# A change to a kernel

A Trainium2 kernel in raw Bass. Each change is traced through the code before it is run; then its result is given, and at the end why.

## The inputs

From the reference program:

~~~python
D_MODEL = 1024
BATCH = 1
SEQ = 256
DEPTH = 4
CHUNK = 64
N_MIXERS = 3
NORM_EPS = 1e-6
N_SUBLAYER_NORMS = 6
HG_EXPAND = 128
HG_HEADS = D_MODEL // HG_EXPAND
HG_F_DIM = HG_HEADS * HG_EXPAND
HG_V_DIM = D_MODEL // HG_HEADS
HG_BLOCK = 16
HG_MID = HG_BLOCK // 2
DA_HEAD_DIM = 64
DA_HEADS = D_MODEL // (2 * DA_HEAD_DIM)
DA_Q_BLOCK = 128
POOL_WINDOWS = (2, 4, 8, 16)
POOL_GROUPS = len(POOL_WINDOWS)
POOL_GROUP_DIM = D_MODEL // POOL_GROUPS
D_FF = 2816
N_A = (DEPTH + 2) // 3
N_B = (DEPTH + 1) // 3
N_C = DEPTH // 3
DEPTH_2 = 2
N_HYB = (DEPTH_2 + 1) // 2
N_REC = DEPTH_2 // 2
CONV_K = 4
D_SSM = D_MODEL
SSM_HEAD_DIM = 64
SSM_HEADS = D_SSM // SSM_HEAD_DIM
SSM_GROUPS = 2
SSM_STATE = 128
SSM_CONV_DIM = D_SSM + 2 * SSM_GROUPS * SSM_STATE
SSD_CHUNK = 128
FOX_HEAD_DIM = 128
FOX_HEADS = 8
D_FOX = FOX_HEADS * FOX_HEAD_DIM
Q_BLOCK = 128
HYB_IN = D_SSM + SSM_CONV_DIM + SSM_HEADS + 3 * D_FOX + FOX_HEADS
D_RNN = D_MODEL
RNN_BLOCKS = 8
RG_LRU_C = 8.0
def setup_inputs(seed=0):
    out = dict(first_inputs(seed))
    for name, value in second_inputs(seed + 1).items():
        if name != "x":
            out[name + "_2"] = value
    return out
def setup_inputs(seed=0):
    import zlib
    import numpy as np
    out = dict(_drawn_inputs(seed))
    spreads = {}
    factors = {'ssm_conv_b_2': 5.172,
     'ssm_d_2': 2.833,
     'ssm_norm_g_2': 10.138,
     'rec_b_a_2': 46.761,
     'rec_b_x_2': 21.878,
     'fox_b_f_2': 2.829}
    for name, (base, spread) in spreads.items():
        noise = np.random.default_rng([zlib.crc32(name.encode()), seed]).standard_normal(out[name].shape)
        drawn = base * np.exp(spread * noise) if base else spread * noise
        out[name] = __import__('jax').numpy.asarray(drawn.astype(out[name].dtype))
    for name, factor in factors.items():
        out[name] = (out[name] * factor).astype(out[name].dtype)
    return out
~~~

## The kernel

This version passes the check below. Parts that the changes do not touch are left out, as marked.

~~~python
import math
from contextlib import ExitStack
import numpy as np
import concourse.bass as bass
import concourse.mybir as mybir
from concourse.alu_op_type import AluOpType as ALU
F32 = mybir.dt.float32
F32R = mybir.dt.float32r
I32 = mybir.dt.int32
ACT = mybir.ActivationFunctionType
AX_X = mybir.AxisListType.X
P = 128
T = 256
TT = T // P
D = 1024
KD = D // P
FF = 2816
KF = FF // P
PC = 256
KH = KF // 2
EPS = 1e-6
SSM_H = 16
# ... lines 23 to 25 left out
VEC_GAIN1, VEC_GAIN2 = 0, 24
VEC_LB = 36
VEC_POOL_SCALE, VEC_SSM_NORM = 40, 41
VEC_REC_CONV_W, VEC_REC_CONV_B, VEC_REC_BA, VEC_REC_BX, VEC_REC_LAM = 42, 46, 47, 48, 49
VEC_SSM_CONV_X, VEC_SSM_CONV_BX = 50, 54
# ... lines 31 to 115 stand in the diff
    for n, s in enumerate(subs):
        s["n"], s["fill"] = n, fills
        fills += {FFN: 1, HYB: 1, HGRN: 2, DIFF: 2, POOL: 2, REC: 2}[s["kind"]]
        s["ls0"], s["it"], s["seconds"] = log1ps, hgrns, seconds
        seconds += s["kind"] in (POOL, REC)
        log1ps += s["kind"] in (HYB, REC)
        hgrns += s["kind"] == HGRN
        if s["kind"] == FFN:
            s["ffn"] = ffns
            ffns += 1
        for seg in s["segs"]:
            seg.g0 = panels
            panels += 2 * seg.bodies
            flat.append(seg)
            if seg.role == "down":
                seg.d0 = downs
                downs += seg.bodies
    for seg, nxt in zip(flat, flat[1:] + [None]):
        seg.next = nxt
    ctx = ExitStack()
    with ctx:
        def sb(name, shape, dt=F32):
            return ctx.enter_context(nc.sbuf_tensor(name, shape, dt))
        sems = {}
        def sem(name):
            if name not in sems:
                sems[name] = ctx.enter_context(nc.semaphore(name))
            return sems[name]
        raw = sb("raw", [P, 2, KH * PC])
        whi = sb("whi", [P, 2, KH * PC], F32R)
        wlo = sb("wlo", [P, 2, KH * PC], F32R)
# ... lines 147 to 157 left out
        vec = sb("vec", [P, KD, NVEC])
        ones = sb("ones", [P, P])
        ident = sb("ident", [P, P])
# ... lines 161 to 163 left out
        small = sb("small", [P, 8])
        lbw = sb("lbw", [P, KD, 6])
        rec_col = sb("rec_col", [P, 6, KD])
        dist = sb("dist", [P, TT, T])
# ... lines 168 to 172 left out
        steps = sb("steps", [P, 16])
# ... lines 174 to 176 left out
        mix = sb("mix", [P, MB, KD, T])
# ... lines 178 to 181 left out
        pp = ctx.enter_context(nc.psum_tensor("pp", [P, 4, 2 * T], F32))
        pm = ctx.enter_context(nc.psum_tensor("pm", [P, 4, 2 * T], F32))
# ... lines 184 to 188 left out
        def two(buf):
            return buf.rearrange("p (a t) -> p a t", a=2)
        def seg_loop(eng, seg, body, peel_first=False, unroll=False):
# ... lines 192 to 197 left out
            first = 1 if peel_first else 0
# ... lines 199 to 212 left out
        def fill_hi(act, fill, src, gain=None):
# ... lines 214 to 221 left out
        def fill_lo(dve, fill, src, gain=None):
# ... lines 223 to 244 left out
        def flat2(buf):
            return buf.rearrange("p k t -> p (k t)")
        def tok(buf):
            return flat2(buf).rearrange("p (a d) -> p a d", a=TT)
        def hi_of_second(act, s, pair, src):
            q = slice(2 * pair, 2 * pair + 2)
            act.wait_ge(sem("second_ready"), 4 * s["seconds"] + SECOND_ORDER[s["kind"]].index(pair) + 1)
            nc.scalar.activation(xs2[:, q, 0:T], src[:, q, :], ACT.Copy).then_inc(sem("second_hi"), 1)
        def lo_of_second(dve, s, pair, src):
            q = slice(2 * pair, 2 * pair + 2)
            dve.wait_ge(sem("second_hi"), 4 * s["seconds"] + SECOND_ORDER[s["kind"]].index(pair) + 1)
# ... lines 256 to 262 left out
        def act_rec(act, s, read_out, split, rstd):
# ... lines 264 to 275 left out
            for n, (slot, k0, dst) in enumerate(REC_QUARTERS):
# ... lines 277 to 280 left out
                half = slice(4 * slot, 4 * slot + 4)
# ... lines 282 to 299 left out
            for half in range(2):
                act.wait_ge(sem("rec_one_minus_a2"), half + 1)
# ... lines 302 to 305 left out
            for half in range(2):
                act.wait_ge(sem("rec_gated"), half + 1)
# ... lines 308 to 311 left out
        def dve_rec(dve, s, read_out, split):
            v, seg = nc.vector, s["segs"][1]
            def hook(p):
# ... lines 315 to 317 left out
                if p < 4:
                    dve_conv(dve, R_CONV, R_X, (2 * p, 2 * p + 1), VEC_REC_CONV_W, VEC_REC_CONV_B)
                    v.memset(small[:, 1:2], 0.0).then_inc(sem("second_ready"), 1)
# ... lines 321 to 337 left out
            for n, (slot, k0, dst) in enumerate(REC_QUARTERS):
# ... lines 339 to 342 left out
                half = slice(4 * slot, 4 * slot + 4)
# ... lines 344 to 354 left out
            def gates(p):
# ... lines 356 to 362 left out
                if p == 1:
                    v.memset(small[:, 2:3], 0.0).then_inc(sem("rec_gates"), 1)
            read_out(s["segs"][2], s, lambda p: R_GATE[:, 4 + 2 * p:6 + 2 * p, :], hook=gates)
            v.memset(R_A[:, :, 0:1], 0.0)
            for half, q in enumerate(halves):
                dve.wait_ge(sem("rec_sqrt"), half + 1)
# ... lines 369 to 394 left out
        def dve_conv(dve, dst, src, tiles, w_row, b_row, vec_tile=lambda k: k):
# ... lines 396 to 435 left out
        def dve_pool(dve, s, read_out, split):
# ... lines 437 to 447 left out
            def means(p):
                dve.drain()
                g, q, src = 3 - p, pool_tiles(p), P_U
                for n in range(g + 1):
# ... lines 452 to 455 left out
                    src = dst
# ... lines 457 to 463 left out
            for slot in range(2):
                dve.wait_ge(sem("corr_copied"), seg.g0 + slot + 1)
                q = slice(4 * slot, 4 * slot + 4)
                v.tensor_tensor(P_OUT[:, q, :], (pp, pm)[slot][:, :, 0:T], P_CORR[:, q, :], ALU.add).then_inc(sem("panel_out"), 1)
# ... lines 468 to 523 left out
        def pe_at_step(pe, s, groups):
            n0, dg, mm = 0, P // groups, nc.tensor.matmul
            def step(name, j):
# ... lines 527 to 536 left out
                elif name.startswith("scores"):
# ... lines 538 to 540 left out
                    for g in range(groups):
                        rows = slice(g * dg, (g + 1) * dg)
# ... lines 543 to 645 left out
        def act_diff(act, s, read_out, split, rstd):
            step = act_at_step(act, s, 2, DA_SCALE)
            def hook(p):
                if p == 0:
                    act.wait_ge(sem("diff_lambda_sums"), 1)
                    nc.scalar.activation(small[:, 2:4], small[:, 0:2], ACT.Exp).then_inc(sem("diff_lambda_exp"), 1)
# ... lines 652 to 659 left out
        def dve_diff(dve, s, read_out, split):
# ... lines 661 to 664 left out
            def hook(p):
                if p == 0:
# ... lines 667 to 672 left out
                    v.tensor_reduce(small[:, 0:2], product, AX_X, ALU.add).then_inc(sem("diff_lambda_sums"), 1)
# ... lines 674 to 708 left out
        def hg_dst(p):
            kind, j = hg_panel(p)
# ... lines 711 to 802 left out
        def dve_hgrn(dve, s, read_out, split):
            v = nc.vector
            it, n0 = s["it"], 4 * s["it"]
            if s["layer"] > 0:
                rows = vec[:, :, VEC_LB:VEC_LB + 4]
# ... lines 808 to 821 left out
            def step(name, j):
                n = n0 + j + 1
                f, b, d, q, k = (hg(x, j) for x in ("f", "b", "d", "q", "k"))
                heads = slice(2 * j, 2 * j + 2)
# ... lines 826 to 874 left out
                elif name == "mask":
# ... lines 876 to 881 left out
                    v.memset(small[:, 0:1], 0.0).then_inc(sem("hgrn_masked"), 1)
# ... lines 883 to 907 left out
            v.memset(small[:, 1:2], 0.0).then_inc(sem("hgrn_gates"), 1)
# ... lines 909 to 1030 left out
        def act_hyb(act, s, read_out, split, rstd):
            e_buf, w_buf, _, ln_buf = H_LOG1P
            def step(name):
                if name == "exp":
                    act.wait_ge(sem("log1p_negabs"), s["ls0"] + 1)
                    nc.scalar.activation(e_buf, e_buf, ACT.Exp).then_inc(sem("log1p_exp"), 1)
                    nc.scalar.activation(small[:, 0:1], vec[:, 0, VEC_A_LOG:VEC_A_LOG + 1], ACT.Exp).then_inc(sem("hyb_a"), 1)
# ... lines 1038 to 1075 left out
            for it in range(SSM_H):
# ... lines 1077 to 1080 left out
                nc.scalar.activation(fox_turned(it)[:, 0:nk], pp[:, 2, 0:nk], ACT.Copy).then_inc(sem("fox_wT"), 1)
# ... lines 1082 to 1099 left out
        def dve_hyb(dve, s, read_out, split):
# ... lines 1101 to 1103 left out
            def step(name):
# ... lines 1105 to 1135 left out
                elif name.startswith("conv"):
# ... lines 1137 to 1141 left out
                    v.memset(small[:, 1:2], 0.0).then_inc(sem("hyb_conv"), 1)
# ... lines 1143 to 1148 left out
                elif name in ("x0", "x1"):
                    t = int(name[-1])
                    for half in range(2):
                        dve.wait_ge(sem("x_tokens"), 2 * t + half + 1)
# ... lines 1153 to 1174 left out
            v.memset(small[:, 2:3], 0.0).then_inc(sem("hyb_values"), 1)
# ... lines 1176 to 1199 left out
            def take(hd):
                dve.wait_ge(sem("fox_out"), 2 * hd + 2)
                v.tensor_copy(y[:, hd, :], pp[:, hd % 2, 0:T]).then_inc(sem("fox_out_read"), 1)
# ... lines 1203 to 1239 left out
        def pe_hyb(pe, s, products, last_products, out_products, first_of, keep_clock):
# ... lines 1241 to 1244 left out
            def turn(src, dst, signal):
                for b in range(4):
                    t, half = b // 2, b % 2
# ... lines 1248 to 1290 left out
            def scores(it):
# ... lines 1292 to 1296 left out
                mm(pm[:, it % 2, 0:nk], ident[:, FOX_ROW + hd:FOX_ROW + hd + 1].to_broadcast([P, P]), H_CUM[:, 0:nk],
                   start=False, stop=True).then_inc(sem("fox_scores"), 1)
            def sums_on_all(hd):
                if hd:
                    pe.wait_ge(sem("seg_log"), hd)
                mm(pm[:, 2, 0:T], ident[:, hd:hd + 1].to_broadcast([P, P]), H_ACS, start=True, stop=True
# ... lines 1303 to 1306 left out
            for it in range(SSM_H):
                if it < SSM_H - 1:
# ... lines 1309 to 1311 left out
                for k in range(it % 2 + 1):
                    e = nc.tensor.transpose(pp[:, 2, k * P:(k + 1) * P], fox_weights(it)[:, k * P:(k + 1) * P], ident[:, :])
# ... lines 1314 to 1318 left out
                for c in range(TT):
                    e = mm(seg_bank(it // 2)[r:r + SSM_HD, c * P:(c + 1) * P], tok(H_X)[:, c, it * SSM_HD:(it + 1) * SSM_HD],
# ... lines 1321 to 1326 left out
                for k in range(qt + 1):
                    e = mm(pp[:, hd % 2, qt * P:(qt + 1) * P], tok(H_VT)[:, k, hd * P:(hd + 1) * P],
                           fox_turned(it)[:, k * P:(k + 1) * P], start=(k == 0), stop=(k == qt))
                e.then_inc(sem("fox_out"), 1)
            pe.wait_ge(sem("fox_scores_read"), SSM_H)
# ... lines 1332 to 1336 left out
            keep_clock(16, 1)
            last_products(s, hs, x_wait=(sem("cat_lo"), 3), second_half=KD)
        ACT_MIX = {HGRN: act_hgrn, DIFF: act_diff, POOL: act_pool, HYB: act_hyb, REC: act_rec}
        DVE_MIX = {HGRN: dve_hgrn, DIFF: dve_diff, POOL: dve_pool, HYB: dve_hyb, REC: dve_rec}
        PE_MIX = {HGRN: pe_hgrn, DIFF: pe_diff, POOL: pe_pool, HYB: pe_hyb, REC: pe_rec}
# ... lines 1342 to 1379 stand in the diff
            for seg in flat:
                start = int(seg.g0 == 0)
                if seg.bodies - start == 1:
                    load(seg, start, 0, seg.g0 + 2 * start)
                    load(seg, start, 1, seg.g0 + 2 * start + 1)
                elif seg.role == "heads":
                    for i in range(start, seg.bodies):
                        for slot in range(2):
                            load(seg, i, slot, 2 * i + slot + seg.g0)
                elif seg.bodies > start:
# ... lines 1390 to 1403 stand in the diff
            pool.memset(causal[:, :, :], 0.0)
            odd = sibling[:, :].rearrange("p (m e t) -> p m e t", e=2, t=HGB)
            pool.memset(odd[:, :, 0, :], 0.0)
            pool.memset(odd[:, :, 1, :], 1.0)
            pool.iota(mix[:, 2, 0:2, :].bitcast(I32), pattern=[[P, TT], [-1, T]], base=0, channel_multiplier=1)
            pool.iota(mix[:, 2, 2, 0:16].bitcast(I32), pattern=[[1, 16]], base=1, channel_multiplier=0)
            pool.memset(eps[:, :], EPS)
            pool.memset(ident[:, :], 0.0)
            pool.drain()
            pool.affine_select(out=ident[:, :], in_=ident[:, :], compare_op=ALU.not_equal, fill=1.0, base=0,
# ... lines 1414 to 1416 left out
            pool.affine_select(out=causal[:, :, :], in_=causal[:, :, :], compare_op=ALU.is_ge, fill=BIG, base=0,
                               pattern=[[P, TT], [-1, T]], channel_multiplier=1)
# ... lines 1419 to 1428 left out
            def add(dst, src):
                return nc.gpsimd.tensor_tensor(dst, dst, src, ALU.add)
            with pool.Fori(0, len(subs)) as n:
                pool.wait_ge(sem("squares_ready"), 5 * n + 1)
                for half in (4, 2):
                    add(sq[:, 0:half, :], sq[:, half:2 * half, :])
# ... lines 1435 to 1445 left out
        @block.scalar
        def _(act):
            def split(slot, landed, cols):
                act.wait_ge(sem("raw_landed_" + "AB"[slot]), landed)
                nc.scalar.activation(whi[:, slot, 0:cols], raw[:, slot, 0:cols], ACT.Copy).then_inc(sem("weights_hi"), 1)
            def rstd(dst, n, width=D):
                act.wait_ge(sem("squares_summed"), n + 1)
                nc.scalar.activation(rln[:, :], psum_stat, ACT.Ln, bias=eps[:, 0:1], scale=1.0 / width)
                act.drain()
                nc.scalar.activation(dst, rln[:, :], ACT.Exp, scale=-0.5).then_inc(sem("rstd_ready"), 1)
            def split_pair(n, pair):
                if pair == 0:
                    act.wait_ge(sem("raw_landed_B"), 16 * (subs[n + 1]["segs"][0].g0 // 2 + 1))
                o = slice(2 * pair * PC, (2 * pair + 2) * PC)
                nc.scalar.activation(whi[:, 1, o], raw[:, 1, o], ACT.Copy
# ... lines 1461 to 1467 stand in the diff
                nc.scalar.activation(sq, h[:, :, :], ACT.Square).then_inc(sem("squares_ready"), 1)
            def square_output(s, pair):
                out_seg = s["segs"][-1]
                act.wait_ge(sem("panel_out"), out_seg.g0 + (pair + 1) * out_seg.bodies // 2)
                nc.scalar.activation(sq[:, 2 * pair:2 * pair + 2, :], y[:, 2 * pair:2 * pair + 2, :], ACT.Square
                                     ).then_inc(sem("squares_ready"), 1)
            def scale_output(s, pair):
                g = s["gain"] + 1
                for k in (2 * pair, 2 * pair + 1):
                    e = nc.scalar.activation(upd[:, k, :], y[:, k, :], ACT.Copy, scale=vec[:, k, g:g + 1])
                e.then_inc(sem("output_scaled"), 1)
            def close_sublayer(s):
                more = s["n"] + 1 < len(subs)
# ... lines 1481 to 1490 left out
            def read_out(seg, s, after_first=None, hook=None):
# ... lines 1492 to 1494 left out
                def body(i, nxt):
                    g = 2 * i + seg.g0
                    for slot in range(2):
                        act.wait_ge(sem("panel_done"), g + (slot + 1))
                        nc.scalar.activation(two(corr[:, slot, :]), corr_half(slot), ACT.Copy).then_inc(sem("corr_copied"), 1)
                        if closing and i == seg.bodies - 1 and slot == 1:
                            break
                        if nxt:
                            split(slot, 16 * i + 16 * (seg.g0 // 2 + 2), nxt)
                        if closing and (seg.bodies == 2 or slot == 1):
                            pair = 2 * i + slot if seg.bodies == 2 else i
# ... lines 1506 to 1509 left out
                        if seg.role == "ffn":
                            f = s["ffn"] * seg.bodies
# ... lines 1512 to 1514 left out
                            else:
                                act.wait_ge(sem("hidden_ready"), i + (f + 1))
                                nc.scalar.activation(hs[:, bass.ds(2 * i, 2), 0:T], two(hid[:, :]), ACT.Copy
                                                     ).then_inc(sem("hidden_hi"), 1)
# ... lines 1519 to 1530 stand in the diff
                    read_out(segs[1], s)
                else:
                    ACT_MIX[s["kind"]](act, s, read_out, split, rstd)
                close_sublayer(s)
        @block.vector
        def _(dve):
            v = nc.vector
            def split(slot, count, cols):
                dve.wait_ge(sem("weights_hi"), count)
                v.tensor_tensor(wlo[:, slot, 0:cols], raw[:, slot, 0:cols], whi[:, slot, 0:cols].bitcast(F32),
                                ALU.subtract).then_inc(sem("weights_lo"), 1)
            def lo_pair(s, pair):
                dve.wait_ge(sem("x_hi"), 4 * s["fill"] + pair + 1)
                for k in (2 * pair, 2 * pair + 1):
                    e = v.scalar_tensor_tensor(xs[:, k, T:2 * T], h[:, k, :], vec[:, k, s["gain"]:s["gain"] + 1],
                                               xs[:, k, 0:T].bitcast(F32), ALU.mult, ALU.subtract)
                e.then_inc(sem("x_lo"), 1)
            def split_pair(n, pair):
                if pair == 3:
                    dve.wait_ge(sem("weights_hi"), subs[n + 1]["segs"][0].g0 + 2)
                else:
                    dve.wait_ge(sem("first_b_hi"), 3 * n + pair + 1)
                o = slice(2 * pair * PC, (2 * pair + 2) * PC)
                v.tensor_tensor(wlo[:, 1, o], raw[:, 1, o], whi[:, 1, o].bitcast(F32), ALU.subtract
                                ).then_inc(sem("weights_lo" if pair == 3 else "first_b_lo"), 1)
            def close_sublayer(s, nxt):
# ... lines 1557 to 1562 left out
                for pair in range(4):
                    q = slice(2 * pair, 2 * pair + 2)
# ... lines 1565 to 1567 left out
                    v.tensor_tensor(h[:, q, :], h[:, q, :], upd[:, q, :], ALU.add).then_inc(sem("h_ready"), 1)
                    if nxt is not None and pair:
                        lo_pair(nxt, pair - 1)
                if nxt is not None:
                    split_pair(n, 3)
                    dve.drain()
                    lo_pair(nxt, 3)
            def read_out(seg, s, dst=None, hook=None):
                opening, closing = seg is s["segs"][0], seg is s["segs"][-1]
                r2 = rpre[:, :].rearrange("p (a t) -> p a t", a=1).to_broadcast([P, 2, T])
                def body(i, nxt):
                    g = 2 * i + seg.g0
                    for slot in range(2):
                        t = two(tsum[:, slot, :])
                        y2 = y[:, 2 * i:2 * i + 2, :] if seg.role == "down" else None
                        if seg.role == "down" and slot == 1:
# ... lines 1584 to 1587 left out
                            v.tensor_tensor(y2, y2, two(corr[:, slot, :]), ALU.add).then_inc(sem("panel_out"), 1)
                        else:
                            to = y2 if y2 is not None else t
                            if seg.role == "out":
                                to = y[:, 4 * i + 2 * slot:4 * i + 2 * slot + 2, :]
                            dve.wait_ge(sem("corr_copied"), g + (slot + 1))
                            v.tensor_tensor(to, main_half(slot), two(corr[:, slot, :]), ALU.add).then_inc(sem("panel_out"), 1)
                        wait_rstd = opening and isinstance(i, int) and i == 0 and slot == 0
                        split_now = seg.role in ("down", "out") or wait_rstd
                        if nxt and split_now and not (closing and i == seg.bodies - 1 and slot == 1):
                            split(slot, g + (slot + 3), nxt)
                        if seg.role in ("down", "out"):
# ... lines 1600 to 1603 left out
                        if seg.role == "ffn":
                            f = s["ffn"] * seg.bodies
                            if slot == 0:
                                v.tensor_tensor(two(gate[:, :]), t, r2, ALU.mult).then_inc(sem("gate_ready"), 1)
# ... lines 1608 to 1613 left out
                        elif seg.role == "small":
                            v.tensor_tensor(dst[slot], tsum[:, slot, slot * T:slot * T + T], rpre[:, :], ALU.mult)
                        elif seg.role == "heads":
                            if s["kind"] not in (HGRN, DIFF):
                                kind, pair, signal = None, 0, None
                            elif s["kind"] == HGRN:
                                (kind, pair), pairs0, turned = hg_panel(2 * i + slot), 4 * s["it"], "hgrn_turned"
                                signal = {"f": "hgrn_projected", "v": "hgrn_values"}.get(kind)
                            else:
                                (kind, pair), pairs0, turned = at_panel(2 * i + slot), 0, "at_values_turned"
                                signal = {"k": "at_keys_in", "v": "at_values_in"}.get(kind)
                            if kind == "v" and pair:
# ... lines 1626 to 1629 left out
                        else:
                            v.tensor_tensor(dst[:, bass.ds(4 * i + 2 * slot, 2), :], t, r2, ALU.mult)
                        if nxt and not split_now:
                            split(slot, g + (slot + 3), nxt)
                        if seg.role == "ffn" and slot == 1:
                            dve.wait_ge(sem("hidden_hi"), i + (f + 1))
                            v.tensor_tensor(hs[:, bass.ds(2 * i, 2), T:2 * T], two(hid[:, :]),
                                            hs[:, bass.ds(2 * i, 2), 0:T].bitcast(F32), ALU.subtract
                                            ).then_inc(sem("hidden_lo"), 1)
                        if hook is not None:
# ... lines 1640 to 1650 stand in the diff
            dve.drain()
            v.scalar_tensor_tensor(dist[:, :, :], dist[:, :, :], -1.0, dist[:, :, :], ALU.mult, ALU.max)
# ... lines 1653 to 1670 stand in the diff
                    read_out(segs[0], s)
                    read_out(segs[1], s)
# ... lines 1673 to 1684 stand in the diff
            def tile_product(seg, slot, ft, x, k, x_k):
                bank, c = pp[:, 2 * slot + ft, :], k * PC + ft * P
                mm(bank, whi[:, slot, c:c + P], x[:, x_k, :], start=(k == 0), stop=False)
                return mm(bank[:, 0:T], wlo[:, slot, c:c + P], x[:, x_k, 0:T], start=False, stop=(k == seg.kt - 1))
# ... lines 1689 to 1709 left out
            def products(seg, x, first=None, x_wait=None, second_half=0, b_wait=None, hook=None):
                def body(i, nxt):
                    g = 2 * i + seg.g0
                    for slot in range(2):
# ... lines 1714 to 1719 left out
                        for ft in range(2):
                            for k in range(seg.kt):
# ... lines 1722 to 1726 left out
                if first is not None:
                    first()
                    start = 1
                if hook is not None or x_wait is not None or seg.bodies - start <= 1:
                    for i in range(start, seg.bodies):
                        body(i, 0)
                else:
                    with pe.Fori(start, seg.bodies) as i:
# ... lines 1735 to 1747 left out
                mm(psum_stat, ones[:, :], sq[:, 0, :], start=True, stop=False)
                pe.wait_ge(sem("squares_ready"), 5 * s["n"] + 5)
                mm(psum_stat, ones[:, :], sq[:, 6, :], start=False, stop=False)
                mm(psum_stat, ones[:, :], sq[:, 7, :], start=False, stop=True).then_inc(sem("squares_summed"), 1)
# ... lines 1752 to 1775 stand in the diff
                    products(segs[0], xs, first=lambda: first_of(s))
                    f = s["ffn"] * segs[0].bodies
                    last_products(s, hs, x_wait=(sem("hidden_lo"), f + 6), second_half=KH,
# ... lines 1779 to 1807 stand in the diff
~~~

## The check

Each version is built for the chip and then run in the instruction-level simulator with its race detector on. The run must end, and the outputs must be finite and agree with the reference within bounds. A version can fail by a data race, a semaphore race, a deadlock, NaN or inf, wrong values, a read of memory that it has not written, or a refusal by the build. The simulator fills memory that was never written with NaN and refuses most reads of bytes that still belong to an earlier tile.

## Change 1, to the kernel above

~~~diff
--- before.py
+++ after.py
@@ -31,85 +31,44 @@
 VEC_SSM_CONV_BC, VEC_SSM_CONV_BBC = 55, 59
 VEC_GNORM, VEC_SUBLN, VEC_DT_BIAS, VEC_A_LOG, VEC_FOX_B = 60, 62, 63, 64, 65
 NVEC = 66
-N_TABLE_LOADS = 19
 FOX_ROW = 120
 FFN, HGRN, DIFF, POOL, HYB, REC = "ffn", "hgrn", "diff", "pool", "hyb", "rec"
 class Segment:
-    def __init__(self, role, kt, bodies, source, width=PC):
-        self.role, self.kt, self.bodies, self.source, self.width = role, kt, bodies, source, width
-def columns(w, first=0):
-    def source(i, slot):
-        return w[:, bass.ds(first + (2 * i + slot) * PC, PC)].rearrange("(k p) c -> p k c", p=P)
-    return source
-def gate_and_up(w):
-    def source(i, slot):
-        return w[:, bass.ds(slot * FF + i * PC, PC)].rearrange("(k p) c -> p k c", p=P)
-    return source
-def row_halves(w, rows):
-    def source(i, slot):
-        return w[slot * rows:(slot + 1) * rows, bass.ds(i * PC, PC)].rearrange("(k p) c -> p k c", p=P)
-    return source
-def hgrn_panels(w):
-    def source(i, slot):
-        p = 2 * i + slot
-        kind, j = ((1, 0, 2)[p % 3], p // 3) if p < 12 else (3, p - 12)
-        return w[:, kind * D + j * PC:kind * D + (j + 1) * PC].rearrange("(k p) c -> p k c", p=P)
-    return source
-def listed(w, firsts):
-    def source(i, slot):
-        first = firsts[2 * i + slot]
-        return w[:, first:first + PC].rearrange("(k p) c -> p k c", p=P)
-    return source
-def qkv_panels(w):
-    def source(i, slot):
-        p = 2 * i + slot
-        return w[:, (p % 3) * D + (p // 3) * PC:][:, 0:PC].rearrange("(k p) c -> p k c", p=P)
-    return source
+    def __init__(self, role, kt, bodies, name, width=PC):
+        self.role, self.kt, self.bodies, self.name, self.width = role, kt, bodies, name, width
 def build(nc, a, out):
-    def ffn(w_in, w_out, gain):
+    def ffn(n, gain):
         return dict(kind=FFN, gain=gain, segs=[
-            Segment("ffn", KD, FF // PC, gate_and_up(w_in)),
-            Segment("down", KH, D // PC, row_halves(w_out, FF // 2))])
-    def out_proj(w):
-        return Segment("out", KD, D // PC // 2, columns(w))
+            Segment("ffn", KD, FF // PC, f"ffn_in_{n}"), Segment("down", KH, D // PC, f"ffn_out_{n}")])
+    def out_proj(name):
+        return Segment("out", KD, D // PC // 2, name)
     subs = []
     for l in range(4):
         g = VEC_GAIN1 + 6 * l
-        subs.append(ffn(a["ffn1_w_in"][l], a["ffn1_w_out"][l], g))
+        subs.append(ffn(2 * l, g))
         if l % 3 == 0:
             j = l // 3
             subs.append(dict(kind=HGRN, gain=g + 2, layer=l, j=j, segs=[
-                Segment("heads", KD, 4 * D // (2 * PC), hgrn_panels(a["hgrn_w_in"][j])), out_proj(a["hgrn_w_out"][j])]))
+                Segment("heads", KD, 4 * D // (2 * PC), f"hgrn_in_{j}"), out_proj(f"hgrn_out_{j}")]))
         elif l == 1:
             subs.append(dict(kind=DIFF, gain=g + 2, layer=l, segs=[
-                Segment("heads", KD, 3 * D // (2 * PC), qkv_panels(a["diff_w_in"][0])), out_proj(a["diff_w_out"][0])]))
+                Segment("heads", KD, 3 * D // (2 * PC), "diff_in"), out_proj("diff_out")]))
         else:
-            wg = a["pool_w_group"][0]
             subs.append(dict(kind=POOL, gain=g + 2, segs=[
-                Segment("heads", KD, D // (2 * PC), listed(a["pool_w_in"][0], [3 * PC, 2 * PC, PC, 0])),
-                Segment("group", 4, 1, lambda i, slot: wg[2 * slot:2 * slot + 2].rearrange("g (t p) c -> p (g t) c", p=P)),
-                out_proj(a["pool_w_out"][0])]))
-        subs.append(ffn(a["ffn2_w_in"][l], a["ffn2_w_out"][l], g + 4))
+                Segment("heads", KD, D // (2 * PC), "pool_in"), Segment("group", 4, 1, "pool_group"), out_proj("pool_out")]))
+        subs.append(ffn(2 * l + 1, g + 4))
     for l in range(2):
         g = VEC_GAIN2 + 6 * l
-        subs.append(ffn(a["ffn_w_in_2"][l, 0], a["ffn_w_out_2"][l, 0], g))
+        subs.append(ffn(8 + 2 * l, g))
         if l == 0:
-            w = a["hyb_w_in_2"][0]
-            n_zx, n_qkv = 1024 + 1536, 3 * D
             subs.append(dict(kind=HYB, gain=g + 2, segs=[
-                Segment("small", KD, 1, lambda i, slot: w[:, (n_zx, n_zx + 16 + n_qkv + 8 - PC)[slot]:][:, 0:PC].rearrange(
-                    "(k p) c -> p k c", p=P)),
-                Segment("heads", KD, n_zx // (2 * PC), listed(w, [2 * D, 2 * D + PC] + [D + PC * k for k in range(4)] + [PC * k for k in range(4)])),
-                Segment("heads", KD, n_qkv // (2 * PC), lambda i, slot: columns(w, n_zx + 16)(i, slot)),
-                Segment("down", KD, D // PC, row_halves(a["hyb_w_out_2"][0], D))]))
+                Segment("small", KD, 1, "hyb_small"), Segment("heads", KD, (D + 1536) // (2 * PC), "hyb_zx"),
+                Segment("heads", KD, 3 * D // (2 * PC), "hyb_qkv"), Segment("down", KD, D // PC, "hyb_out")]))
         else:
-            wa, wx = a["rec_w_a_2"][0], a["rec_w_x_2"][0]
             subs.append(dict(kind=REC, gain=g + 2, segs=[
-                Segment("heads", KD, 3, listed(a["rec_w_in_2"][0], [D, D + PC, D + 2 * PC, D + 3 * PC, 0, PC])),
-                Segment("block", KD, 1, lambda i, slot: (wa, wx)[slot].rearrange("n p c -> p n c"), width=P),
-                Segment("heads", KD, 1, listed(a["rec_w_in_2"][0], [2 * PC, 3 * PC])),
-                out_proj(a["rec_w_out_2"][0])]))
-        subs.append(ffn(a["ffn_w_in_2"][l, 1], a["ffn_w_out_2"][l, 1], g + 4))
+                Segment("heads", KD, 3, "rec_in_first"), Segment("block", KD, 1, "rec_block", width=P),
+                Segment("heads", KD, 1, "rec_in_last"), out_proj("rec_out")]))
+        subs.append(ffn(9 + 2 * l, g + 4))
     panels = fills = ffns = downs = 0
     log1ps = hgrns = seconds = 0
     flat = []
@@ -1342,38 +1301,16 @@
         block = ctx.enter_context(nc.Block())
         @block.sync
         def _(sp):
-            sp.dma_start(tok(mix[:, 1]), a["x"][0].rearrange("(a p) d -> p a d", p=P)).then_inc(sem("x_loaded"), 16)
             def load(seg, i, slot, g):
                 if g is not None:
                     sp.wait_ge(sem("weights_hi"), g - 1)
                     sp.wait_ge(sem("weights_lo"), g - 1)
-                sp.dma_start(raw[:, slot, 0:seg.kt * seg.width].rearrange("p (k c) -> p k c", c=seg.width),
-                             seg.source(i, slot)).then_inc(sem("raw_landed_" + "AB"[slot]), 16)
-            for slot in range(2):
-                load(flat[0], 0, slot, None)
-            rows = flat2(mix[:, 0])
-            sp.wait_ge(sem("table_cleared"), 1)
-            def row(r, src, n=1, c0=0, c=D):
-                sp.dma_start(rows[r:r + n, c0:c0 + c], src).then_inc(sem("table_loaded"), 16)
-            row(VEC_GAIN1, a["norm_gains"].rearrange("l s d -> (l s) d"), 24)
-            row(VEC_GAIN2, a["norm_g_2"].rearrange("l s d -> (l s) d"), 12)
-            row(VEC_LB, a["hgrn_lb_raw"], 4)
-            row(VEC_POOL_SCALE, a["pool_scale"])
-            row(VEC_SSM_NORM, a["ssm_norm_g_2"])
-            row(VEC_REC_CONV_W, a["rec_conv_w_2"][0], 4)
-            row(VEC_REC_CONV_B, a["rec_conv_b_2"])
-            row(VEC_REC_BA, a["rec_b_a_2"])
-            row(VEC_REC_BX, a["rec_b_x_2"])
-            row(VEC_REC_LAM, a["rec_lambda_2"])
-            row(VEC_SSM_CONV_X, a["ssm_conv_w_2"][0][:, 0:D], 4)
-            row(VEC_SSM_CONV_BX, a["ssm_conv_b_2"][:, 0:D])
-            row(VEC_SSM_CONV_BC, a["ssm_conv_w_2"][0][:, D:D + 512], 4, 0, 512)
-            row(VEC_SSM_CONV_BBC, a["ssm_conv_b_2"][:, D:D + 512], 1, 0, 512)
-            row(VEC_GNORM, a["hgrn_gnorm"], 2, 0, P)
-            row(VEC_SUBLN, a["diff_subln"], 1, 0, P)
-            row(VEC_DT_BIAS, a["ssm_dt_bias_2"], 1, 0, 16)
-            row(VEC_A_LOG, a["ssm_a_log_2"], 1, 0, 16)
-            row(VEC_FOX_B, a["fox_b_f_2"], 1, FOX_ROW, 8)
+                sp.dma_start(raw[:, slot, 0:seg.kt * seg.width], a[seg.name][2 * i + slot]
+                             ).then_inc(sem("raw_landed_" + "AB"[slot]), 16)
+            load(flat[0], 0, 0, None)
+            sp.dma_start(h[:, :, :], a["x_by_feature"]).then_inc(sem("x_loaded"), 16)
+            sp.dma_start(vec[:, :, :], a["vectors"]).then_inc(sem("vectors_loaded"), 16)
+            load(flat[0], 0, 1, None)
             sp.dma_start(lamrow[:, :], a["diff_lambda"].rearrange("o f d -> o (f d)").to_broadcast([P, 4 * 64])
                          ).then_inc(sem("rows_loaded"), 16)
             sp.dma_start(skiprow[:, :], a["ssm_d_2"].to_broadcast([P, SSM_H])).then_inc(sem("rows_loaded"), 16)
@@ -1390,14 +1327,13 @@
                     with sp.Fori(start, seg.bodies) as i:
                         load(seg, i, 0, 2 * i + seg.g0)
                         load(seg, i, 1, 2 * i + (seg.g0 + 1))
-            for t in range(TT):
-                sp.wait_ge(sem("result_ready"), t + 1)
-                sp.dma_start(out[0, t * P:(t + 1) * P, :], mix[:, 0].rearrange("p k t -> p (k t)")[:, t * D:(t + 1) * D]
-                             ).then_inc(sem("result_stored"), 16)
-            sp.wait_ge(sem("result_stored"), 16 * TT)
+            for pair in range(4):
+                q = slice(2 * pair, 2 * pair + 2)
+                sp.wait_ge(sem("h_ready"), 4 * len(subs) + pair + 1)
+                sp.dma_start(out[:, q, :], h[:, q, :]).then_inc(sem("result_stored"), 16)
+            sp.wait_ge(sem("result_stored"), 16 * 4)
         @block.gpsimd
         def _(pool):
-            pool.memset(mix[:, 0], 0.0).then_inc(sem("table_cleared"), 1)
             pool.memset(ones[:, :], 1.0)
             pool.memset(tri[:, :], 1.0)
             pool.memset(keep[:, :], 1.0)
@@ -1461,7 +1397,8 @@
                                      ).then_inc(sem("weights_hi" if pair == 3 else "first_b_hi"), 1)
             def open_sublayer(s):
                 for pair in range(4):
-                    act.wait_ge(sem("h_ready"), 4 * s["n"] + pair + 1)
+                    if s["n"]:
+                        act.wait_ge(sem("h_ready"), 4 * s["n"] + pair + 1)
                     for k in (2 * pair, 2 * pair + 1):
                         e = nc.scalar.activation(xs[:, k, 0:T], h[:, k, :], ACT.Copy, scale=vec[:, k, s["gain"]:s["gain"] + 1])
                     e.then_inc(sem("x_hi"), 1)
@@ -1519,12 +1456,14 @@
                         if hook is not None:
                             hook(2 * i + slot)
                 seg_loop(act, seg, body, peel_first=after_first is not None, unroll=closing or hook is not None)
-            for slot in range(2):
-                split(slot, 16, flat[0].kt * flat[0].width)
             nc.scalar.preload_act_table_set("natural_log_exp_and_others")
-            act.wait_ge(sem("vectors_ready"), 1)
+            split(0, 16, flat[0].kt * flat[0].width)
+            act.wait_ge(sem("x_loaded"), 16)
+            act.wait_ge(sem("vectors_loaded"), 16)
             for s in subs:
                 open_sublayer(s)
+                if s["n"] == 0:
+                    split(1, 16, flat[0].kt * flat[0].width)
                 segs = s["segs"]
                 if s["kind"] == FFN:
                     read_out(segs[0], s, after_first=lambda: rstd(rpre[:, :], 2 * s["n"]))
@@ -1640,11 +1579,15 @@
                             hook(2 * i + slot)
                 seg_loop(dve, seg, body, peel_first=opening, unroll=closing or hook is not None)
                 dve.drain()
-            for b in range(4):
-                dve.wait_ge(sem("x_turned"), b + 1)
-                v.tensor_copy(h[:, 2 * b:2 * b + 2, :], two(pp[:, b, :])).then_inc(sem("h_ready"), 1)
-            for slot in range(2):
-                split(slot, slot + 1, flat[0].kt * flat[0].width)
+            dve.wait_ge(sem("vectors_loaded"), 16)
+            for g in (1, 5):
+                half = vec[:, :, 0:36].rearrange("p k (l s) -> p k l s", s=6)[:, :, :, g]
+                e = v.tensor_scalar(half, half, 0.5, None, ALU.mult)
+            e.then_inc(sem("vectors_ready"), 1)
+            split(0, 1, flat[0].kt * flat[0].width)
+            for pair in range(4):
+                lo_pair(subs[0], pair)
+            split(1, 2, flat[0].kt * flat[0].width)
             dve.wait_ge(sem("constants_ready"), 1)
             v.tensor_copy(dist[:, :, :], mix[:, 2, 0:2, :].bitcast(I32))
             v.tensor_copy(steps[:, :], mix[:, 2, 2, 0:16].bitcast(I32))
@@ -1653,18 +1596,6 @@
             dve.drain()
             for t in range(TT):
                 v.memset(dist[0:64, t, t * P + 64:(t + 1) * P], BIG)
-            for b in range(2):
-                dve.wait_ge(sem("vectors_turned"), b + 1)
-                v.tensor_copy(vec[:, 4 * b:4 * b + 4, :],
-                              pm[:, b, :].rearrange("p (k r) -> p k r", r=P)[:, :, 0:NVEC])
-            dve.drain()
-            for g in (1, 5):
-                half = vec[:, :, 0:36].rearrange("p k (l s) -> p k l s", s=6)[:, :, :, g]
-                e = v.tensor_scalar(half, half, 0.5, None, ALU.mult)
-            e.then_inc(sem("vectors_ready"), 1)
-            dve.drain()
-            for pair in range(4):
-                lo_pair(subs[0], pair)
             for s, following in zip(subs, subs[1:] + [None]):
                 segs = s["segs"]
                 if s["kind"] == FFN:
@@ -1673,12 +1604,6 @@
                 else:
                     DVE_MIX[s["kind"]](dve, s, read_out, split)
                 close_sublayer(s, following)
-            for t in range(TT):
-                for half in range(2):
-                    dve.wait_ge(sem("result_turned"), 2 * t + half + 1)
-                    e = v.tensor_copy(mix[:, 0].rearrange("p k t -> p (k t)")[:, t * D + half * 512:t * D + half * 512 + 512],
-                                      pp[:, half, :])
-                e.then_inc(sem("result_ready"), 1)
         @block.tensor
         def _(pe):
             mm = nc.tensor.matmul
@@ -1752,24 +1677,6 @@
             def out_products(s, fill):
                 last_products(s, xs, first=lambda: first_pair(s["segs"][-1], fill, None))
             pe.wait_ge(sem("constants_ready"), 1)
-            pe.wait_ge(sem("x_loaded"), 16)
-            xin = mix[:, 1].rearrange("p k t -> p (k t)").rearrange("p (a d) -> p a d", a=TT)
-            for b in range(4):
-                for k in range(2):
-                    for t in range(TT):
-                        f = 2 * b + k
-                        e = nc.tensor.transpose(pp[:, b, k * T + t * P:k * T + t * P + P], xin[:, t, f * P:f * P + P],
-                                                ident[:, :])
-                e.then_inc(sem("x_turned"), 1)
-            pe.wait_ge(sem("table_loaded"), 16 * N_TABLE_LOADS)
-            for b in range(2):
-                for k in range(4):
-                    f = 4 * b + k
-                    e = nc.tensor.transpose(pm[:, b, k * P:k * P + NVEC],
-                                            mix[:, 0].rearrange("p k t -> p (k t)")[0:NVEC, f * P:f * P + P],
-                                            ident[0:NVEC, 0:NVEC])
-                e.then_inc(sem("vectors_turned"), 1)
-            pe.wait_ge(sem("h_ready"), 4)
             for s in subs:
                 segs = s["segs"]
                 if s["kind"] == FFN:
@@ -1779,29 +1686,79 @@
                                   b_wait=(sem("hidden_lo"), f + segs[0].bodies))
                 else:
                     PE_MIX[s["kind"]](pe, s, products, last_products, out_products, first_of, keep_clock)
-            pe.wait_ge(sem("h_ready"), 4 * len(subs) + 4)
-            for t in range(TT):
-                for half in range(2):
-                    if t:
-                        pe.wait_ge(sem("result_ready"), t)
-                    for k in range(4):
-                        e = nc.tensor.transpose(pp[:, half, k * P:k * P + P], h[:, 4 * half + k, t * P:t * P + P], ident[:, :])
-                    e.then_inc(sem("result_turned"), 1)
-INS = ["x", "norm_gains", "ffn1_w_in", "ffn1_w_out", "ffn2_w_in", "ffn2_w_out", "hgrn_w_in", "hgrn_gnorm",
-       "hgrn_w_out", "hgrn_lb_raw", "diff_w_in", "diff_lambda", "diff_subln", "diff_w_out", "pool_w_in",
-       "pool_w_group", "pool_scale", "pool_w_out", "norm_g_2", "ffn_w_in_2", "ffn_w_out_2", "hyb_w_in_2",
-       "ssm_conv_w_2", "ssm_conv_b_2", "ssm_dt_bias_2", "ssm_a_log_2", "ssm_d_2", "ssm_norm_g_2", "fox_b_f_2",
-       "hyb_w_out_2", "rec_w_in_2", "rec_conv_w_2", "rec_conv_b_2", "rec_w_a_2", "rec_b_a_2", "rec_w_x_2",
-       "rec_b_x_2", "rec_lambda_2", "rec_w_out_2"]
+def by_partition(w):
+    return w.reshape(-1, P, w.shape[-1]).transpose(1, 0, 2).reshape(P, -1)
+def panels_at(w, firsts, width=PC):
+    return np.stack([by_partition(w[:, c:c + width]) for c in firsts])
+def row_halves(w):
+    half = w.shape[0] // 2
+    return np.stack([by_partition(w[r:r + half, c:c + PC]) for c in range(0, D, PC) for r in (0, half)])
+def packed_weights(inputs):
+    steps = list(range(0, D, PC))
+    pairs = [c for j in range(FF // PC) for c in (j * PC, FF + j * PC)]
+    ffn_in = [w for l in range(4) for w in (inputs["ffn1_w_in"][l], inputs["ffn2_w_in"][l])]
+    ffn_out = [w for l in range(4) for w in (inputs["ffn1_w_out"][l], inputs["ffn2_w_out"][l])]
+    ffn_in += [inputs["ffn_w_in_2"][l, i] for l in range(2) for i in range(2)]
+    ffn_out += [inputs["ffn_w_out_2"][l, i] for l in range(2) for i in range(2)]
+    w = {}
+    for n in range(12):
+        w[f"ffn_in_{n}"], w[f"ffn_out_{n}"] = panels_at(ffn_in[n], pairs), row_halves(ffn_out[n])
+    for j in range(2):
+        w[f"hgrn_in_{j}"] = panels_at(inputs["hgrn_w_in"][j], [kind * D + c for c in steps for kind in (1, 0, 2)]
+                                      + [3 * D + c for c in steps])
+        w[f"hgrn_out_{j}"] = panels_at(inputs["hgrn_w_out"][j], steps)
+    w["diff_in"] = panels_at(inputs["diff_w_in"][0], [kind * D + c for c in steps for kind in range(3)])
+    w["diff_out"] = panels_at(inputs["diff_w_out"][0], steps)
+    w["pool_in"], w["pool_out"] = panels_at(inputs["pool_w_in"][0], steps[::-1]), panels_at(inputs["pool_w_out"][0], steps)
+    w["pool_group"] = np.stack([by_partition(inputs["pool_w_group"][0][g:g + 2].reshape(-1, PC)) for g in (0, 2)])
+    hyb, n_zx = inputs["hyb_w_in_2"][0], D + 1536
+    w["hyb_small"] = panels_at(hyb, [n_zx, hyb.shape[1] - PC])
+    w["hyb_zx"] = panels_at(hyb, [2 * D, 2 * D + PC] + [D + c for c in steps] + steps)
+    w["hyb_qkv"] = panels_at(hyb, [n_zx + SSM_H + c for c in range(0, 3 * D, PC)])
+    w["hyb_out"] = row_halves(inputs["hyb_w_out_2"][0])
+    rec = inputs["rec_w_in_2"][0]
+    w["rec_in_first"] = panels_at(rec, [D + c for c in steps] + steps[:2])
+    w["rec_in_last"], w["rec_out"] = panels_at(rec, steps[2:]), panels_at(inputs["rec_w_out_2"][0], steps)
+    w["rec_block"] = np.stack([by_partition(inputs[n][0].reshape(-1, P)) for n in ("rec_w_a_2", "rec_w_x_2")])
+    return w
+def packed_vectors(inputs):
+    rows = np.zeros((NVEC, D), np.float32)
+    def row(r, src, c0=0):
+        src = np.asarray(src).reshape(-1, np.asarray(src).shape[-1])
+        rows[r:r + src.shape[0], c0:c0 + src.shape[1]] = src
+    row(VEC_GAIN1, inputs["norm_gains"])
+    row(VEC_GAIN2, inputs["norm_g_2"])
+    row(VEC_LB, inputs["hgrn_lb_raw"])
+    row(VEC_POOL_SCALE, inputs["pool_scale"])
+    row(VEC_SSM_NORM, inputs["ssm_norm_g_2"])
+    row(VEC_REC_CONV_W, inputs["rec_conv_w_2"][0])
+    row(VEC_REC_CONV_B, inputs["rec_conv_b_2"])
+    row(VEC_REC_BA, inputs["rec_b_a_2"])
+    row(VEC_REC_BX, inputs["rec_b_x_2"])
+    row(VEC_REC_LAM, inputs["rec_lambda_2"])
+    row(VEC_SSM_CONV_X, inputs["ssm_conv_w_2"][0][:, 0:D])
+    row(VEC_SSM_CONV_BX, inputs["ssm_conv_b_2"][:, 0:D])
+    row(VEC_SSM_CONV_BC, inputs["ssm_conv_w_2"][0][:, D:])
+    row(VEC_SSM_CONV_BBC, inputs["ssm_conv_b_2"][:, D:])
+    row(VEC_GNORM, inputs["hgrn_gnorm"])
+    row(VEC_SUBLN, inputs["diff_subln"])
+    row(VEC_DT_BIAS, inputs["ssm_dt_bias_2"])
+    row(VEC_A_LOG, inputs["ssm_a_log_2"])
+    row(VEC_FOX_B, inputs["fox_b_f_2"], FOX_ROW)
+    return rows.reshape(NVEC, KD, P).transpose(2, 1, 0)
 def kernel(**inputs):
     import concourse.bacc as bacc
     from concourse.bass_utils import run_bass_kernel_spmd
+    inputs = {name: np.asarray(value) for name, value in inputs.items()}
+    arrays = packed_weights(inputs)
+    arrays["vectors"] = packed_vectors(inputs)
+    arrays["x_by_feature"] = inputs["x"][0].T.reshape(KD, P, T).transpose(1, 0, 2)
+    arrays["diff_lambda"], arrays["ssm_d_2"] = inputs["diff_lambda"], inputs["ssm_d_2"]
+    arrays = {name: np.ascontiguousarray(value) for name, value in arrays.items()}
     nc = bacc.Bacc("TRN2", target_bir_lowering=False, num_devices=1)
-    arrays, aps = {}, {}
-    for name in INS:
-        arrays[name] = np.ascontiguousarray(inputs[name])
-        aps[name] = nc.dram_tensor(name, arrays[name].shape, mybir.dt.from_np(arrays[name].dtype),
-                                   kind="ExternalInput").ap()
-    out = nc.dram_tensor("out", (1, T, D), F32, kind="ExternalOutput").ap()
+    aps = {name: nc.dram_tensor(name, value.shape, mybir.dt.from_np(value.dtype), kind="ExternalInput").ap()
+           for name, value in arrays.items()}
+    out = nc.dram_tensor("out", (P, KD, T), F32, kind="ExternalOutput").ap()
     build(nc, aps, out)
-    return run_bass_kernel_spmd(nc, [arrays], core_ids=[0]).results[0]["out"]
+    by_feature = run_bass_kernel_spmd(nc, [arrays], core_ids=[0]).results[0]["out"]
+    return by_feature.transpose(1, 0, 2).reshape(D, T).T[None]
~~~

### Trace

1. The hunks in order, without judgement.
 - `Segment` takes a name instead of a source function; the builders `ffn`, `out_proj` and each mixer name packed DRAM arrays. `N_TABLE_LOADS` goes.
 - Sync: `load` reads `a[seg.name][2 * i + slot]` into `raw[:, slot, ...]`. The table DMAs go. `h` and `vec` are loaded directly, with `x_loaded` and `vectors_loaded`.
 - Sync tail: four stores from `h` to `out[:, q, :]`, behind waits on `h_ready`.
 - GpSimd: the clear of `mix[:, 0]` and `table_cleared` go.
 - Scalar: `open_sublayer` waits on `h_ready` only when `s["n"]` is nonzero. The start order becomes split 0, waits, open, split 1.
 - Vector: the PSUM copies into `h` (`h_ready`) and `vec` go, as do the final copies. Gain halving, `split` and `lo_pair` are reordered.
 - Tensor: input, table and output transposes go, with `pe.wait_ge(sem("h_ready"), 4)`.
 - Host: packing functions, new DRAM shapes, and a transpose of the result.

2. Panel contents. Does the FFN order match the old source? Before, slot 0 read columns `i * PC` and slot 1 read `FF + i * PC`. Now `pairs` lists `j*PC, FF+j*PC`, and entry `2*i+slot` picks the same. At i=0 these are 0 and 2816; at i=5, 1280 and 4096; at i=10, 2560 and 5376. `by_partition` yields [P, 8*256] = [P, 2048], as `seg.kt * seg.width` = 8*256. For "down", `row_halves` gives 1408 rows per half, or 11*256 = 2816 columns, and its order is c outer, r inner, so entry 2i+slot is (c=i, half=slot). These agree.

3. The other panels. HGRN: p=0 was kind 1, j 0; p=1 kind 0; p=2 kind 2; p=12 kind 3, j 0. The new list has the same order. Pool firsts 768, 512, 256, 0 equal `steps[::-1]`. Hybrid small: the width is 2560+16+3072+8 = 5656, and 5656-256 = 5400 equals the old second start. Recurrent: D, D+256, D+512, D+768, 0, 256, then 512, 768. The block reshape is [1024,128] to [P, 8*128]. All close on `panels_at`.

4. Vectors. Old rows were transposed per 128-column block so that `vec[p, k, r]` = row r, column k*128+p. The new `rows.reshape(NVEC, KD, P).transpose(2, 1, 0)` is [P, KD, NVEC], the same element. `x_by_feature` gives `h[p,k,t] = x[t, k*128+p]`, as the transposes did. The result side inverts it: [KD,P,T] to [D,T], `.T[None]` to [1,T,D].

5. Start of the Vector queue. It waits `vectors_loaded` >= 16, then halves columns 1, 7, ..., 31 and 5, 11, ..., 35 of `vec`. Meanwhile Scalar, also past `vectors_loaded`, reads column `s["gain"]` = 0 for subs[0]. Do these share bytes? Column 0 is not of the form 6l+1 or 6l+5, so no element is shared. `lo_pair(subs[0], ...)` on Vector also reads column 0, so the removed drain guarded nothing that it reads.
 Scalar later reads column `gain + 1` = 1 in `scale_output`. `square_output` waits on `panel_out`, which Vector increments after the printed `dve.drain()` that follows the halving; the order of the two calls in `close_sublayer` is left out.

6. `h` at the start. The x DMA writes it. Scalar reads behind `act.wait_ge(sem("x_loaded"), 16)`, the full count the Trainium skill's DMA page requires for landed data. Vector's `lo_pair` waits `x_hi` >= pair+1, an increment by Scalar after that wait. Both first readers are ordered.

7. The first splits. Scalar's split 0 makes `weights_hi` 1; `open_sublayer` posts `x_hi` 1..4 and squares; split 1 makes it 2. Vector: `split(0, 1, ...)`, four `lo_pair`s on x_hi 1..4, `split(1, 2, ...)`. Scalar waits for nothing from Vector here, so there is no cycle. Sync's next load, for g=2, needs `weights_hi` >= 1 and `weights_lo` >= 1; g=3 needs 2. These counts are reachable.

8. The removed Vector copies carried `.then_inc(sem("h_ready"), 1)`, four times. Which increments remain? The x DMA increments `x_loaded` only. The only printed increment left is in Vector's `close_sublayer`: `v.tensor_tensor(h[:, q, :], h[:, q, :], upd[:, q, :], ALU.add).then_inc(sem("h_ready"), 1)`, four per sublayer. Are the waits renumbered?
 - Before: after the prologue 4, after sublayer 0 it is 8, after sublayer n-1 it is 4n+4. `open_sublayer` waits `4 * s["n"] + pair + 1`: 1..4 for n=0, 5..8 for n=1. The removed Tensor wait for `4 * len(subs) + 4` matches the final total exactly, so the printed sites account for the whole count.
 - After: 0 after the prologue, 4 after sublayer 0, 4n after sublayer n-1. The wait still reads `4 * s["n"] + pair + 1`, under `if s["n"]`. For n=1, pair 0 it asks 5.

9. Does anything lift the count to 5 before Scalar gets there? Vector in `close_sublayer` of sublayer 0: pair 0 adds (1), pair 1 adds (2), then `lo_pair(nxt, 0)` waits `x_hi` >= 4*fill+1. The FFN fills 1, so subs[1] has fill 1 and the wait is for 5. `x_hi` stands at 4 from sublayer 0; its fifth increment is in Scalar's `open_sublayer(subs[1])`, behind the wait for `h_ready` >= 5. Vector therefore stops with `h_ready` at 2, and Scalar waits for 5. Even if Vector ran through all four pairs, the count would be 4. Scalar and Vector wait for each other, and Tensor and Sync stall behind them.

10. Tail. There are 4*3 + 2*3 = 18 sublayers. The stores wait for `4 * 18 + pair + 1` = 73..76, while the closes alone give 72. The same missing four increments would block the stores too.

11. Remaining points. The Tensor prologue's use of `pp` and `pm` is gone with its readers, leaving no orphan wait on `x_turned`, `vectors_turned`, `result_turned` or `result_ready` in the printed lines. `mix[:, 2]` still receives the iotas behind `constants_ready`. `a[seg.name][2 * i + slot]` inside `sp.Fori` indexes a DRAM access pattern by a loop expression where `bass.ds` stood before; the Trainium skill does not say whether that builds, so it stays a small risk.

12. Weighing. The packing, the first reads of `h` and `vec`, and the first splits close. The `h_ready` numbering does not: four prologue increments were removed while the waits from sublayer 1 onward, and the new store waits, kept the offset of four. It is met on every schedule at the first change of sublayer, before any output is stored. The forecast is a hang.

Verdict before the run: it deadlocks (chance of passing: 4 in 100).

### Result

The version deadlocked.

~~~text
DeadlockException: Deadlock detected!
simulate(): machine quiescent with 21 timeline(s) still parked — deadlock:
  core 0 I-1224: parked on SemWait { wait: SyncWait { sync_type: semaphore, id: 110, ant_name: Some("squares_ready"), wait_mode: sem_ge_reg, wait_value: None, wait_reg: Some("Pool_tmp_1221") }, receive_overhead_ns: 35 }
  core 0 I-127: parked on SemWait { wait: SyncWait { sync_type: semaphore, id: 106, ant_name: Some("weights_lo"), wait_mode: sem_ge_imm, wait_value: Some(32), wait_reg: None }, receive_overhead_ns: 0 }
  core 0 I-1391: parked on SemWait { wait: SyncWait { sync_type: semaphore, id: 107, ant_name: Some("h_ready"), wait_mode: sem_ge_imm, wait_value: Some(5), wait_reg: None }, receive_overhead_ns: 8 }
[cut]
~~~

## Trying a fix

Steps 8 to 10 found it. I-1391, parked on `h_ready` for 5, is Scalar's `open_sublayer` wait at n=1, pair 0. I-127, on `weights_lo` for 32, stalls downstream; the message is cut. Both printed waits must drop by the four removed increments, keeping direct loads.

~~~diff
--- before.py
+++ after.py
@@ -1330,5 +1330,5 @@
             for pair in range(4):
                 q = slice(2 * pair, 2 * pair + 2)
-                sp.wait_ge(sem("h_ready"), 4 * len(subs) + pair + 1)
+                sp.wait_ge(sem("h_ready"), 4 * (len(subs) - 1) + pair + 1)
                 sp.dma_start(out[:, q, :], h[:, q, :]).then_inc(sem("result_stored"), 16)
             sp.wait_ge(sem("result_stored"), 16 * 4)
@@ -1399,5 +1399,5 @@
                 for pair in range(4):
                     if s["n"]:
-                        act.wait_ge(sem("h_ready"), 4 * s["n"] + pair + 1)
+                        act.wait_ge(sem("h_ready"), 4 * (s["n"] - 1) + pair + 1)
                     for k in (2 * pair, 2 * pair + 1):
                         e = nc.scalar.activation(xs[:, k, 0:T], h[:, k, :], ACT.Copy, scale=vec[:, k, s["gain"]:s["gain"] + 1])
~~~

At n=1 Scalar now waits for 1 to 4, each met by the matching add of sublayer 0, so `x_hi` reaches 5 and Vector goes on. The stores wait for 69 to 72, and the closes give 72. A left-out `h_ready` wait with the old offset, or a fault later in the kernel that the deadlock hid, remains possible; both look less likely than a pass. Chance of passing: 86 in 100.

The patched version passed the check.

The run confirms that both counts are reachable and that the check passes to the end; the patched version was not run on a chip. The patch cures the fault, adds no order, and gives up neither an overlap nor the direct loads. "Both printed waits must drop" is too strong: four increments posted on `h_ready` after the x load, and before the closes of sublayer 0, should serve too (not run). No run tested either hunk alone. The forecast's left-out `h_ready` wait was a guess, and the pass shows no harm from one.

## Why change 1 failed

The rule comes from the code and the message: a wait for at least a count needs increments that still exist and add up to that count. Before the change, the four prologue copies into `h` posted the first four, and they made the offset of four in every later wait true. A chip would hang too (not run): the counts do not depend on the simulator, and the Trainium skill's page "Debugging Trainium Hangs" names unsatisfiable semaphore waits as a cause.

The trace in hindsight. The verdict before the run was right. Steps 8 and 9 decided it, and both hold. Step 10's arithmetic for the stores also holds.

Step 3 is false in "All close on `panels_at`": `rec_block` is built by `np.stack([by_partition(...)`, without `panels_at`, and so is `pool_group`; both keep the old layout.

The failing version reached simulation, so step 11's doubt about indexing with `2 * i + slot` inside `Fori` is settled, and the patched version keeps that indexing. Step 5 left the order of calls in `close_sublayer` open, as those lines are left out; the patched version passed with them unchanged.

To carry over. When a change removes instructions that increment a semaphore, whether the first ones or later ones, recount every remaining absolute wait on that semaphore whose count included them, from the first such wait to the kernel's tail.
